# A change to a kernel

A Trainium2 kernel in raw Bass. Each change is traced through the code before it is run; then its result is given, and at the end why.

## The inputs

From the reference program:

~~~python
D_MODEL = 2048
BATCH = 1
SEQ = 256
DEPTH = 1
GRID_W = 64
D_MIX = D_MODEL
NH_A = 4
DH_A = D_MIX // 2 // NH_A
W_A = NH_A * DH_A
NH_B = 8
DH_B = (D_MIX - W_A) // NH_B
W_B = NH_B * DH_B
CHUNK = 64
WIN_ROWS_MAX = 8
WIN_COLS = 16
D_FF = ((8 * D_MODEL // 3 + 255) // 256) * 256
CONV_W = 3
N_MOD = 6
N_GATES = 4 * NH_A
IN_SIZES = (W_A, W_A, W_A, W_A, N_GATES, W_B, W_B, W_B)
IN_COLS = sum(IN_SIZES)
IN_SPLITS = tuple(int(s) for s in np.cumsum(IN_SIZES)[:-1])
EPS = 1e-6
DEPTH_2 = 2
N_MIXERS = 2
N_A = (DEPTH_2 + N_MIXERS - 1) // N_MIXERS
N_B = DEPTH_2 // N_MIXERS
NORM_EPS = 1e-6
SGU_BLOCK = 128
SGU_WIDTH = 2 * D_MODEL
SGU_GROUPS = 16
SGU_GROUP_DIM = SGU_WIDTH // SGU_GROUPS
MLA_HEADS = 16
Q_LORA_RANK = 448
KV_LORA_RANK = 512
QK_NOPE_DIM = 128
QK_ROPE_DIM = 64
V_HEAD_DIM = 128
MLA_WIDTH = MLA_HEADS * V_HEAD_DIM
ROPE_THETA = 10000.0
Q_BLOCK = 128
_drawn_inputs = setup_inputs
def setup_inputs(seed=0):
    out = dict(first_inputs(seed))
    for name, value in second_inputs(seed + 1).items():
        if name != "x":
            out[name + "_2"] = value
    return out
def setup_inputs(seed=0):
    import zlib
    import numpy as np
    out = dict(_drawn_inputs(seed))
    spreads = {}
    factors = {'g_norm1': 8.0,
     'g_head_a': 8.0,
     'rpb': 8.0,
     'g_norm2': 8.0,
     'conv_b': 8.0,
     'ada_b_2': 3.246,
     'post_g_2': 2.752,
     'sgu_norm_g_2': 6.012,
     'sgu_b_s_2': 5.077,
     'mla_q_norm_g_2': 8.0,
     'mla_kv_norm_g_2': 3.817}
    for name, (base, spread) in spreads.items():
        noise = np.random.default_rng([zlib.crc32(name.encode()), seed]).standard_normal(out[name].shape)
        drawn = base * np.exp(spread * noise) if base else spread * noise
        out[name] = __import__('jax').numpy.asarray(drawn.astype(out[name].dtype))
    for name, factor in factors.items():
        out[name] = (out[name] * factor).astype(out[name].dtype)
    return out
~~~

## The kernel

This version passes the check below. Parts that the changes do not touch are left out, as marked.

~~~python
from contextlib import ExitStack
import concourse.bass as bass
import numpy as np
from concourse import mybir
F32 = mybir.dt.float32
F32R = mybir.dt.float32r
ALU = mybir.AluOpType
ACT = mybir.ActivationFunctionType
AX = mybir.AxisListType
P = 128
D = 2048
KC = D // P
T = 256
TT = T // P
WCOLS = 512
PIECE = 2048
SLOTS = 4
# ... lines 18 to 24 stand in the diff
NH_B, DH_B = 8, 128
GRID_W, WIN_COLS = 64, 16
D_FF = 5632
FC = D_FF // P
FH = FC // 2
SGU_W = 4096
SC = SGU_W // P
# ... lines 32 to 38 stand in the diff
GROW = 36
GPAD = KC * GROW + P - GROW
# ... lines 41 to 58 stand in the diff
    _q += NPIECES[_name]
    _u += NUSES[_name]
    _h += NUSES[_name] if _name in HALVED else 0
TOTAL = _q
STAGE_OF = [(n, j) for n in STAGES for j in range(NPIECES[n])]
SH1, SC1, GA1, SH2, SC2, GA2, S0, C0, G0, S1, C1, G1 = range(12)
UNITS = 4
# ... lines 66 to 69 left out
ADA_SPANS = [("ka", 0, 16, 26), ("va", 0, 8, 14), ("qb", 0, 16, 20), ("vb", 0, 15, 16), ("w_out", 0, 13, 20),
# ... lines 71 to 83 left out
for _name, _cols in [("c", KC), ("c2", KC), ("bias", 12 * KC), ("g1", KC), ("ghead", 8), ("g2", KC),
                     ("conv", FC * 4), ("gfinal", KC), ("pre", 2 * KC), ("post", 2 * KC), ("gsgu", SC),
                     ("gq", 4), ("gkv", 4), ("bi", 1), ("bf", 1)]:
    PCOL[_name] = _n
# ... lines 88 to 91 left out
ADDED = {n: PAIRS * (i + 1) for i, n in enumerate(NORMS)}
SUMS = {n: i + 1 for i, n in enumerate(["norm1", "norm2", "final", "finalg", "post0", "pre1", "kv", "q", "post1"])}
H_NORMS = ["norm1", "norm2", "pre0", "pre1"]
A_STEPS = {("va", 7): ("scores", 0), ("qb", 1): ("mix", 0), ("qb", 3): ("norm", 0),
           ("qb", 4): ("scores", 1), ("qb", 6): ("mix", 1), ("kb", 0): ("norm", 1),
           ("kb", 1): ("scores", 2), ("kb", 3): ("mix", 2), ("kb", 5): ("norm", 2),
           ("kb", 6): ("scores", 3), ("vb", 0): ("mix", 3), ("vb", 2): ("norm", 3)}
# ... lines 99 to 106 stand in the diff
    def link(self, ins):
        ins.then_inc(self.sem, 1)
        self.count += 1
        self.eng.wait_ge(self.sem, self.count)
def build(nc, a):
    with ExitStack() as ctx:
        base = (nc.sbuf_base + 63) // 64 * 64
        cursor = [0]
        def at_(name, shape, offset, dt=F32):
            assert base + 4 * (offset + int(np.prod(shape[1:]))) <= nc.sbuf_usable_end, name
            return nc.alloc_sbuf_tensor_at(name, shape, dt, offset=base + 4 * offset)
# ... lines 118 to 121 left out
        def sem(name):
            return ctx.enter_context(nc.semaphore(name))
        x = sb("x", [P, KC, T])
        o_h = cursor[0]
# ... lines 126 to 128 left out
        w_lo = at_("w_lo", [P, SLOTS, PIECE], o_raw, F32R)
        w_hi = sb("w_hi", [P, HSLOTS, PIECE], F32R)
# ... lines 131 to 136 left out
        ident = sb("ident", [P, P])
        ones = sb("ones", [P, P])
        rstd = sb("rstd", [P, T])
        o_ssq = cursor[0]
# ... lines 141 to 146 left out
        small_m = sb("small_m", [P, 4, 4, 2])
# ... lines 148 to 159 left out
        va = work("va", [P, TT, 1024], 4096)
# ... lines 161 to 164 left out
        vb = work("vb", [P, TT, 1024], 11264)
# ... lines 166 to 193 left out
        lat_hl = work("lat_hl", [P, 8, 2 * T], 2048, F32R)
        lsq = work("lsq", [P, 8, T], 6144)
        zo = work("zo", [P, MH, T], 8192)
        y1 = work("y1", [P, KC, T], 8192)
        cst = work("cst", [P, 1152], 16384)
        turn, mask_m, cos, sin = cst[:, 0:256], cst[:, 256:640], cst[0:ROPE, 0:256], cst[0:ROPE, 640:896]
        rot, twice = cst[0:ROPE, 896:1024], cst[0:ROPE, 1024:1152]
        kr1 = work("kr1", [P, T], 13312)[0:ROPE, :]
        kro = work("kro", [P, T], 12288)
        krt = work("krt", [P, T], 12544)[0:ROPE, :]
# ... lines 204 to 211 stand in the diff
        px = [ctx.enter_context(nc.psum_tensor(f"px{b}", [P, 512], F32)) for b in range(4)]
# ... lines 213 to 218 stand in the diff
        wmask_in = sem("wmask_in")
        bias_in = sem("bias_in")
        mla_const_in = sem("mla_const_in")
        hi_ready = sem("hi_ready")
        lo_ready = sem("lo_ready")
        piece_done = sem("piece_done")
# ... lines 225 to 276 left out
        tokens_0 = sem("tokens_0")
# ... lines 278 to 301 left out
        lat_lo_ready = sem("lat_lo_ready")
# ... lines 303 to 306 left out
        m_proj = sem("m_proj")
        m_qn = sem("m_qn")
        m_rope = sem("m_rope")
        m_scores = sem("m_scores")
        m_negmax = sem("m_negmax")
        m_exp = sem("m_exp")
        m_probs = sem("m_probs")
        m_pt = sem("m_pt")
        m_ptsb = sem("m_ptsb")
        m_num = sem("m_num")
        m_gated = sem("m_gated")
        m_hi = sem("m_hi")
        o_ready = sem("o_ready")
        out_done = sem("out_done")
        slot_full = [sem(f"slot_full{s}") for s in range(SLOTS)]
        ada_full = [sem(f"ada_full{s}") for s in range(2 * ASLOTS)]
# ... lines 323 to 329 stand in the diff
            c = c + PCOL[name]
            return par[rows, c:c + 1] if isinstance(c, int) else par[rows, bass.ds(c, 1)]
        def pcols(name, n, c=0):
            return par[:, PCOL[name] + c:PCOL[name] + c + n]
        def mod(v, c):
# ... lines 335 to 338 left out
        def halves(ap, n=2):
            return ap.rearrange("p (a b) -> p a b", a=n)
        def whole(ap):
            return ap.bitcast(F32)
        def both(ap):
            return lambda c: (ap[:, c, :], ap[:, c, 0:T])
        def piece(stage, j):
            return PBASE[stage] + j
        def done(stage, c):
            return PBASE[stage] + (c + 1) * COLUMNS[stage][1]
        def bank(stage, n):
            return ring[(UBASE[stage] + n) % 3]
        def freed(stage, n):
            return bank_free[(UBASE[stage] + n) % 3], (UBASE[stage] + n) // 3 + 1
        def last_freed(stage):
            return [freed(stage, NUSES[stage] - 1 - r) for r in range(3)]
        def halved(stage, c):
# ... lines 356 to 362 stand in the diff
            sp.dma_start(par[:, :], a["par"]).then_inc(const_in, 16)
            sp.dma_start(ident[:, :], a["ident"]).then_inc(const_in, 16)
            sp.dma_start(flat(x[:, :, :]), a["x"]).then_inc(x_in, 16)
            sp.dma_start(flat(gw[:, :, :]), a["gate_w"]).then_inc(mix_const_in, 16)
            sp.dma_start(flat(mask_a[:, :, :]), a["mask_a"]).then_inc(mix_const_in, 16)
# ... lines 368 to 373 left out
            for q, (stage, j) in enumerate(STAGE_OF):
                if q >= SLOTS:
                    sp.wait_ge(piece_done, q - SLOTS + 1)
                src = a["w_in"][q] if stage in W_IN else a[stage][j]
                sp.dma_start(raw[:, q % SLOTS, 0:elems(q)], src).then_inc(slot_full[q % SLOTS], 16)
# ... lines 379 to 384 left out
        def _(pool):
            for y_, first in ((y0, 0), (y1, 4)):
                for g in range(4):
                    pool.wait_ge(y_scaled, first + g + 1)
                    c = slice(4 * g + 2, 4 * g + 4)
                    pool.tensor_tensor(x[:, c, :], x[:, c, :], y_[:, c, :], ALU.add).then_inc(x_pool, 1)
        @block.tensor
        def _(pe):
            def sums(q):
                for u in SUM_AT.get(q, ()):
                    pe.wait_ge(ada_used, u * APIECES + APIECES)
                    pe.wait_ge(unit_taken, u)
                    for c in range(UCOLS // P):
                        mm = pe.matmul(pv[:, c:c + 1], acc[:, u % 2, c * P:(c + 1) * P], ones[:, 0:1], start=True, stop=True)
                    mm.then_inc(unit_summed, 1)
            def columns(stage, c, src, need=None, late=None, order=None):
                n = UBASE[stage] + c
                dst, kc, parts = ring[n % 3], 0, COLUMNS[stage][1]
                if n >= 3:
                    pe.wait_ge(bank_free[n % 3], n // 3)
                for part in range(parts):
                    q = piece(stage, c * parts + part)
                    count = elems(q) // P
                    sums(q)
                    if late is not None:
                        late()
                    pe.wait_ge(lo_ready, q + 1)
                    wh, wl = (halves(w[:, s, 0:count * P], count) for w, s in ((w_hi, q % HSLOTS), (w_lo, q % SLOTS)))
                    for n_, k in enumerate(order or range(count)):
                        if need is not None and kc % 4 == 0:
                            need(kc // 4)
                        hl, hi = src(kc - n_ + k)
                        last = part == parts - 1 and n_ == count - 1
                        pe.matmul(dst[:, :], wh[:, k, :], hl, start=(kc == 0), stop=False, skip_group_check=True)
# ... lines 419 to 424 stand in the diff
                    q = piece(stage, 4 * blk + part)
                    sums(q)
                    if need is not None:
                        need(part)
                    pe.wait_ge(lo_ready, q + 1)
                    wh, wl = (halves(w[:, s, :], 4) for w, s in ((w_hi, q % HSLOTS), (w_lo, q % SLOTS)))
                    for tt in range(TT):
                        dst = ring[(n + tt) % 3]
                        if part == 0 and n + tt >= 3:
                            pe.wait_ge(bank_free[(n + tt) % 3], (n + tt) // 3)
# ... lines 435 to 440 left out
                        if part == 3 and tt == 0:
                            mm.then_inc(tokens_0, 1)
                    mm.then_inc(piece_done, 1)
# ... lines 444 to 453 left out
            def sum_squares(name, src=ssq, half=0):
                pe.wait_ge(sq_added if src is ssq else sqg_added, ADDED[name] if src is ssq else PAIRS)
# ... lines 456 to 462 left out
            def stage_columns(stage, need=None):
                for c in range(COLUMNS[stage][0]):
                    columns(stage, c, both(h), need if c == 0 else None)
# ... lines 466 to 471 left out
            for kc in range(KC):
                pe.wait_ge(h_ready, kc + 1)
                h_hi, h_lo = h[:, kc, 0:T], h[:, kc, T:2 * T]
                for g in range(2):
                    dst, cols = px[0][:, g * T:(g + 1) * T], slice(kc * GROW, kc * GROW + P)
# ... lines 477 to 480 left out
            def a_head_scores(hd_):
                pe.wait_ge(rows_ready, 1)
                if hd_ == 0:
                    for free, n in last_freed("qa"):
                        pe.wait_ge(free, n)
# ... lines 486 to 551 left out
            def w_in_after(part, j):
# ... lines 553 to 558 left out
                if (part, j) in A_STEPS:
                    step, k = A_STEPS[part, j]
# ... lines 561 to 571 left out
            for c in range(KC):
                columns("w_out", c, mixed, (lambda g: pe.wait_ge(mix_ready, 2 * (g + 1))) if c == 0 else None,
                        order=[*range(8, KC), *range(8)] if c == 0 else None)
            sum_squares("norm2")
            for half in range(2):
                up, down = f"w_up{half}", f"w_down{half}"
                stage_columns(up, h_needed("norm2"))
                for c in range(COLUMNS[down][0]):
                    need = (lambda g: pe.wait_ge(glu_lo_ready, half * FH + min(4 * g + 4, FH))) if c == 0 else None
# ... lines 581 to 605 left out
            for c in range(KC):
                columns("sgu_out", c, both(y), (lambda g: pe.wait_ge(y_lo_ready, 4 * (g + 1))) if c == 0 else None)
# ... lines 608 to 616 left out
            def latent_squares():
# ... lines 618 to 621 left out
                for c in range(4, 8):
                    rows = slice(0, P) if c < 7 else slice(64, P)
                    mm = pe.matmul(px[2][:, T:2 * T], ones[rows, :], lsq[rows, c, :], start=(c == 4), stop=(c == 7))
                mm.then_inc(ss_ready, 1)
            def rotated_key():
                pe.wait_ge(mla_const_in, 16)
                pe.wait_ge(vm_taken, GROUPS)
                pe.matmul(px[1][:, 0:T], rot, lat[0:ROPE, 7, :], start=True, stop=True).then_inc(kr_rot, 1)
            def doubled_key():
                pe.wait_ge(kr_ready, 1)
# ... lines 632 to 696 stand in the diff
            chain = Chain(act, act_step)
            def split(q):
                if q >= HSLOTS:
                    act.wait_ge(piece_done, q - HSLOTS + 1)
                n = elems(q)
                act.wait_ge(slot_full[q % SLOTS], (q // SLOTS + 1) * 16)
                act.activation(w_hi[:, q % HSLOTS, 0:n], raw[:, q % SLOTS, 0:n], ACT.Copy).then_inc(hi_ready, 1)
# ... lines 704 to 706 left out
            def begin(stage, j=0):
                q = piece(stage, j)
                if q + AHEAD < TOTAL:
                    split(q + AHEAD)
                for p in ADA_AT.get(q - 1, ()):
                    if p + ASLOTS < 12 * UNITS * APIECES:
                        load_ada(p + ASLOTS)
            def first_half(stage, c, dst, src=None):
                act.wait_ge(piece_done, done(stage, c))
                act.activation(dst, bank(stage, c)[:, 0:T], ACT.Copy).then_inc(half_out, 1)
            def summed(stage, c):
                act.wait_ge(*freed(stage, c))
            def squares(name, p, src):
# ... lines 720 to 722 left out
                act.activation(flat(sqt[:, :, :]), src, ACT.Square).then_inc(sq_ready, 1)
# ... lines 724 to 726 left out
            def modulate(norm, shift):
                k = H_NORMS.index(norm)
                for kc in range(KC):
                    act.wait_ge(xn_ready, k * KC + kc + 1)
                    act.activation(h[:, kc, 0:T], nt[:, kc % 4, :], ACT.Identity, bias=mod(shift, kc)).then_inc(hh_ready, 1)
# ... lines 732 to 737 left out
            act.activation(flat(gw_hi[:, :, :]), flat(gw[:, :, :]), ACT.Copy).then_inc(gw_hi_ready, 1)
# ... lines 739 to 749 left out
            act.activation(gates[0:GROW, 3, :], gates[0:GROW, 3, :], ACT.Ln, bias=1.0).then_inc(gate_exp, 1)
            def a_head_scores(hd_):
                for d in range(2):
                    r = hd_ + 32 * d
                    act.wait_ge(a_arg, 2 * hd_ + d + 1)
                    for sc in range(TT):
                        act.activation(decay[:, d, sc * T:(sc + 1) * T], decay[:, d, sc * T:(sc + 1) * T], ACT.Exp,
                                       bias=bcol[:, sc, r:r + 1])
                    act.activation(expm[:, d, :], px[1 + d][:, T:2 * T], ACT.Exp).then_inc(a_exp, 1)
# ... lines 759 to 761 left out
            def gate_out(lo, hi):
                summed("oa", hi - 1)
                act.activation(oa[:, lo:hi, :], oa[:, lo:hi, :], ACT.Sigmoid).then_inc(oa_gated, hi - lo)
# ... lines 765 to 774 left out
            def b_exponent(w):
                act.wait_ge(b_negmax, w + 1)
                j = w % 2
                for tt in range(TT):
                    ex = act.activation(s_b[j][:, tt, :], s_b[j][:, tt, :], ACT.Exp, bias=small_b[:, j, 1, tt:tt + 1],
                                        accum_out=small_b[:, j, 2, tt:tt + 1])
# ... lines 781 to 784 left out
            for part, j in W_IN_PIECES:
                dst = w_in_dst[part]
# ... lines 787 to 891 left out
            for c in range(SC):
# ... lines 893 to 896 left out
                if c < 16 and c % 2:
                    step = c // 2
                    tt = step % 4 // 2
                    act.wait_ge(v_mean, tt + 1)
                    for r in range(2):
                        part = step // 4 * 4 + (step % 2 * 2 + r)
                        sq = act.activation(stmp[:, r, :], v_sgu[:, tt, part * 512:(part + 1) * 512], ACT.Square,
                                            accum_out=stat[:, tt, part + 16:part + 17])
                    sq.then_inc(v_sq, 1)
                    act.wait_ge(v_sq, step + 1)
# ... lines 907 to 920 left out
            def y_high(c):
                act.wait_ge(y_ready, c + 1)
                act.activation(y[:, c, 0:T], ztmp[:, c % 4, :], ACT.Copy).then_inc(y_hi_ready, 1)
# ... lines 924 to 957 left out
            def gate_z(c):
                summed("mla_z", c)
                act.activation(zo[:, c, :], zo[:, c, :], ACT.Silu).then_inc(z_silu, 1)
            for c in range(MH):
                begin("mla_z", c)
                if c == 0:
                    for free, n in last_freed("lat"):
                        act.wait_ge(free, n)
# ... lines 966 to 969 left out
                first_half("mla_z", c, zo[:, c, :])
                if c in (3, 5):
                    root({3: "kv", 5: "q"}[c])
                if c == 14:
                    act.wait_ge(kr_twice, 1)
                    act.activation(kro[:, :], px[1][:, T:2 * T], ACT.Copy).then_inc(kro_ready, 1)
                if c == 7:
                    for part in range(2):
# ... lines 978 to 1008 stand in the diff
                    pair_squares("mla_out", "post1", c // 2 - 1, flat(y1[:, c - 2:c, :]))
                first_half("mla_out", c, y1[:, c, :])
            pair_squares("mla_out", "post1", PAIRS - 1, flat(y1[:, KC - 2:KC, :]))
            root("post1")
        @block.vector
        def _(dve):
            chain = Chain(dve, dve_step)
            tt_ = dve.tensor_tensor
            ts_ = dve.tensor_scalar
            stt = dve.scalar_tensor_tensor
            def split(q):
                dve.wait_ge(hi_ready, q + 1)
                n = elems(q)
                tt_(w_lo[:, q % SLOTS, 0:n], raw[:, q % SLOTS, 0:n], whole(w_hi[:, q % HSLOTS, 0:n]),
                    ALU.subtract).then_inc(lo_ready, 1)
            def add_ada(p):
                u, k = divmod(p, APIECES)
                cond, dst = 0 if u < 6 * UNITS else 1, acc[:, u % 2, :]
# ... lines 1027 to 1029 left out
                for r in range(2):
                    w, c = ada[:, p % ASLOTS, r * UCOLS:(r + 1) * UCOLS], csil[:, cond, 2 * k + r:2 * k + r + 1]
                    if k + r == 0:
                        ins = ts_(dst, w, c, None, ALU.mult)
                    else:
                        ins = stt(dst, w, c, dst, ALU.mult, ALU.add)
                    if r == 0:
                        chain.link(ins)
                ins.then_inc(ada_used, 1)
                dve.wait_ge(ada_used, p + 1)
            def take(u):
                dve.wait_ge(unit_summed, u + 1)
                bias = PCOL["bias"] + 4 * u
                tt_(mods[:, 4 * u:4 * u + 4], pv[:, 0:4], par[:, bias:bias + 4], ALU.add).then_inc(unit_taken, 1)
                dve.wait_ge(unit_taken, u + 1)
            def begin(stage, j=0, urgent=None):
                q = piece(stage, j)
                if q + AHEAD < TOTAL:
                    split(q + AHEAD)
                if urgent is not None:
                    urgent()
                for u in TAKE_AT.get(q, ()):
                    take(u)
                for p in ADA_AT.get(q, ()):
                    add_ada(p)
            def second_half(stage, c, dst):
                dve.wait_ge(half_out, halved(stage, c))
                tt_(dst, dst, bank(stage, c)[:, T:2 * T], ALU.add).then_inc(freed(stage, c)[0], 1)
            def first_piece(u, parity, k):
                dve.wait_ge(ada_full[k], u * 16 + 16)
                buf = ada[:, k, :] if k < ASLOTS else e1[:, k - ASLOTS, :]
                for r in range(2):
                    w, c = buf[:, r * UCOLS:(r + 1) * UCOLS], csil[:, 0, 2 * k + r:2 * k + r + 1]
                    dst = acc_first[:, parity, r, :]
                    if k == 0:
                        ins = ts_(dst, w, c, None, ALU.mult)
                    else:
                        dve.wait_ge(first_even if r == 0 else ada_used, u * APIECES + k)
                        ins = stt(dst, w, c, dst, ALU.mult, ALU.add)
                    ins.then_inc(first_even if r == 0 else ada_used, 1)
# ... lines 1070 to 1073 left out
            def add_squares(name, p):
                dve.wait_ge(sq_ready, p + 1 + ADDED[name] - PAIRS)
                tt_(ssq[:, :, :], ssq[:, :, :], sqt[:, :, :], ALU.add).then_inc(sq_added, 1)
            def rsqrt_mean(name, width, half=0, dst=rstd, src=ps):
                dve.wait_ge(ss_ready, SUMS[{"final": "finalg", "kv": "q"}.get(name, name)])
                ts_(rstd[:, :], src[:, half * T:(half + 1) * T], 1.0 / width, EPS, ALU.mult, ALU.add).then_inc(ms_ready, 1)
# ... lines 1080 to 1304 left out
            def mixed_group(g):
                dve.wait_ge(vm_ready, g + 1)
                bs = mixw[:, g // 2 % 2, g % 2, P:2 * P]
                for c in range(2):
                    ins = stt(halves(stmp[:, g % 2, c * T:(c + 1) * T]), halves(px[g % 4][:, c * T:(c + 1) * T]),
# ... lines 1310 to 1314 left out
            for c in range(SC):
                begin("sgu_u", c)
                second_half("sgu_u", c, gu[:, c, :])
                if c == 15:
# ... lines 1319 to 1322 left out
                    for tt in range(TT):
                        dve.wait_ge(v_std, tt + 1)
                        chain.link(dve.reciprocal(stat[:, tt, 29:30], stat[:, tt, 28:29]))
                        ts_(v_sgu[:, tt, :], v_sgu[:, tt, :], stat[:, tt, 29:30], None, ALU.mult).then_inc(v_normed, 1)
                if c >= SC - GROUPS:
                    mixed_group(c - (SC - GROUPS))
            def y_product(c):
                dve.wait_ge(z_silu, c + 1)
                tt_(ztmp[:, c % 4, :], ztmp[:, c % 4, :], gu[:, c, :], ALU.mult).then_inc(y_ready, 1)
            def y_low(c):
                dve.wait_ge(y_hi_ready, c + 1)
                tt_(y[:, c, T:2 * T], ztmp[:, c % 4, :], whole(y[:, c, 0:T]), ALU.subtract).then_inc(y_lo_ready, 1)
# ... lines 1335 to 1353 left out
            def post(stage, name, layer, gate, y_):
                chain.link(tt_(gain[:, 4, :], pcols("post", KC, layer * KC), mods[:, gate * KC:(gate + 1) * KC], ALU.mult))
                rsqrt_mean(name, D)
                for free, n in last_freed(stage):
                    dve.wait_ge(free, n)
                for p in range(PAIRS):
                    for kc in (2 * p, 2 * p + 1):
                        ins = stt(y_[:, kc, :], y_[:, kc, :], gain[:, 4, kc:kc + 1], rstd[:, :], ALU.mult, ALU.mult)
                    if p % 2:
                        ins.then_inc(y_scaled, 1)
                    else:
                        chain.link(ins)
                        xp = x[:, 2 * p:2 * p + 2, :]
                        tt_(xp, xp, y_[:, 2 * p:2 * p + 2, :], ALU.add).then_inc(x_ready, 1)
# ... lines 1368 to 1374 left out
            for c in range(MH):
                begin("mla_z", c)
                second_half("mla_z", c, zo[:, c, :])
                if c == 3:
                    rsqrt_mean("kv", KVR, 0, src=px[2])
                    for k in range(4):
                        ins = stt(lat[:, k, :], lat[:, k, :], pcol("gkv", k), rstd[:, :], ALU.mult, ALU.mult)
                    ins.then_inc(lat_normed, 1)
                    dve.wait_ge(lat_normed, 1)
                if c == 5:
                    rsqrt_mean("q", QR, 1, src=px[2])
                    for k in range(4):
                        rows = slice(0, P) if k < 3 else slice(64, P)
                        ins = stt(lat[rows, 4 + k, :], lat[rows, 4 + k, :], pcol("gq", k, rows), rstd[rows, :], ALU.mult, ALU.mult)
                    ins.then_inc(lat_normed, 1)
                    dve.wait_ge(lat_normed, 2)
                if c == 7:
                    for part in range(2):
                        k = slice(4 * part, 4 * part + 4)
                        dve.wait_ge(lat_hi_ready, part + 1)
                        tt_(lat_hl[:, k, T:2 * T], lat[:, k, :], whole(lat_hl[:, k, 0:T]), ALU.subtract).then_inc(lat_lo_ready, 1)
                if c == 11:
                    dve.wait_ge(kr_rot, 1)
# ... lines 1398 to 1433 stand in the diff
                if c and c % 2 == 0:
                    add_squares("post1", c // 2 - 1)
                second_half("mla_out", c, y1[:, c, :])
            add_squares("post1", PAIRS - 1)
            post("mla_out", "post1", 1, G1, y1)
def constants():
    f = np.float32
    t = np.arange(T)
    mask_a = np.zeros((P, 2, TT, T), f)
    for sc in range(TT):
# ... lines 1444 to 1447 left out
    lo = np.clip(c - WIN_COLS // 2, 0, GRID_W - WIN_COLS)[:, None]
# ... lines 1449 to 1469 left out
def wide_blocks(w):
    kk, n = w.shape
    w = w.reshape(kk // (4 * P), 4, P, n // WCOLS, WCOLS).transpose(3, 0, 2, 1, 4)
    return np.ascontiguousarray(w).reshape(-1, P, PIECE)
def columns_of(v):
    return np.asarray(v).reshape(-1, P).T
def lay_out(i):
# ... lines 1477 to 1481 left out
    def put(name, cols, c=0):
# ... lines 1483 to 1537 left out
    d["sgu_v"] = wide_blocks(w[:, SGU_W:2 * SGU_W])
    ws = i["sgu_w_s_2"][0].transpose(0, 2, 1)
    bs = np.broadcast_to(i["sgu_b_s_2"][0][:, None, :], (GROUPS, P, P))
    d["mix"] = np.ascontiguousarray(np.stack([ws, bs], axis=2).reshape(GROUPS // 2, 2, P, 2, P).transpose(0, 2, 1, 3, 4)).reshape(GROUPS // 2, P, 2, 2 * P)
    d["sgu_out"] = blocks(i["sgu_w_out_2"][0])
    w = i["mla_w_in_2"][0]
    cq, ckv, kr, z = w[:, :QR], w[:, QR:QR + KVR], w[:, QR + KVR:QR + KVR + ROPE], w[:, QR + KVR + ROPE:]
    d["lat"] = blocks(np.concatenate([ckv, cq[:, :384], kr, cq[:, 384:]], axis=1))
    d["mla_z"] = blocks(z)
    uq = i["mla_w_uq_2"][0]
# ... lines 1548 to 1554 stand in the diff
    return {n: np.ascontiguousarray(v, dtype=f) for n, v in d.items()}
def kernel(**inputs):
    import concourse.bacc as bacc
    from concourse.bass_utils import run_bass_kernel_spmd as run
    nc = bacc.Bacc("TRN2", target_bir_lowering=False, num_devices=1)
    arrays = {f"in_{n}": v for n, v in lay_out(inputs).items()}
# ... lines 1561 to 1564 left out
    return np.ascontiguousarray(got.reshape(P, KC, T).transpose(2, 1, 0)).reshape(1, T, D)
~~~

## The check

Each version is built for the chip and then run in the instruction-level simulator with its race detector on. The run must end, and the outputs must be finite and agree with the reference within bounds. A version can fail by a data race, a semaphore race, a deadlock, NaN or inf, wrong values, a read of memory that it has not written, or a refusal by the build. The simulator fills memory that was never written with NaN and refuses most reads of bytes that still belong to an earlier tile. The race detector takes semaphore waits and drains, with what follows from them, as order. Queue order serves between TensorE's matmuls and transposes, except in the row-tile case below; on another engine it does not order a compute instruction's write after an earlier compute instruction's read, whatever the distance. It also counts as data races, when nothing orders them, two engines on one PSUM bank and 32-partition quadrant, reads included; two matmuls from different row tiles of one tiling mode into one bank and quadrant; and two Pool instructions in which different Q7 cores both read or both write the same 16 partitions, the cores being counted from each operand's start partition. A wait on an engine's compute instruction covers its earlier compute instructions. Most reads of SBUF or PSUM bytes last written under another tensor's name are refused, padding included.

## Change 1, to the kernel above

~~~diff
--- before.py
+++ after.py
@@ -18,7 +18,7 @@
 HSLOTS = 3
 AHEAD = 2
 ASLOTS = 4
-BODY = 4
+HBANKS = 4
 EPS = 1e-6
 NEG = -1e30
 NH_A, DH_A = 4, 256
@@ -32,7 +32,7 @@
 GROUPS = 16
 MH, NOPE, ROPE, VD = 16, 128, 64, 128
 QR, KVR = 448, 512
-HEADW = NOPE + 2 * ROPE + NOPE + VD
+HEADW = NOPE + 2 * ROPE + NOPE
 SCALE_A = DH_A ** -0.5
 SCALE_B = DH_B ** -0.5
 SCALE_M = (NOPE + ROPE) ** -0.5
@@ -41,18 +41,18 @@
 COLUMNS = {"ka": (8, 1), "qa": (8, 1), "oa": (8, 1), "qb": (8, 1), "kb": (8, 1), "w_out": (16, 1),
            "w_up0": (2 * FH, 1), "w_down0": (16, 2), "w_up1": (2 * FH, 1), "w_down1": (16, 2), "sgu_u": (SC, 1),
            "sgu_z": (SC, 1), "sgu_out": (16, 2), "lat": (8, 1), "mla_z": (16, 1), "mla_out": (16, 1)}
-TOKENS = {"va": 2, "vb": 2, "sgu_v": 8}
+TOKENS = {"va": 2, "vb": 2, "sgu_v": 8, "mla_v": 4}
 HALVED = ["ka", "qa", "qb", "kb", "oa", "w_up0", "w_up1", "sgu_u", "sgu_z", "sgu_out", "lat", "mla_z", "mla_out"]
 W_IN = ["ka", "qa", "va", "qb", "kb", "vb", "oa"]
 STAGES = W_IN + ["w_out", "w_up0", "w_down0", "w_up1", "w_down1", "sgu_v", "sgu_u", "sgu_z", "sgu_out", "lat", "mla_z",
-                 "heads", "mla_out"]
+                 "mla_v", "heads", "mla_out"]
 NPIECES, NUSES, PBASE, UBASE, HBASE, TBASE, _q, _u, _h, _t = {}, {}, {}, {}, {}, {}, 0, 0, 0, 0
 for _name in STAGES:
     PBASE[_name], UBASE[_name], HBASE[_name], TBASE[_name] = _q, _u, _h, _t
     if _name in COLUMNS:
         NPIECES[_name], NUSES[_name] = COLUMNS[_name][0] * COLUMNS[_name][1], COLUMNS[_name][0]
     elif _name in TOKENS:
-        NPIECES[_name], NUSES[_name] = 4 * TOKENS[_name], TT * TOKENS[_name]
+        NPIECES[_name], NUSES[_name] = (1 if _name == "mla_v" else 4) * TOKENS[_name], TT * TOKENS[_name]
         _t += TOKENS[_name]
     else:
         NPIECES[_name], NUSES[_name] = MH, 0
@@ -99,8 +99,6 @@
 B_WAVES = {("vb", 3): 0, ("vb", 4): 1, ("vb", 5): 2, ("vb", 7): 3, ("oa", 0): 4, ("oa", 1): 5, ("oa", 2): 6, ("oa", 3): 7,
            ("oa", 4): 8, ("oa", 5): 9}
 W_IN_PIECES = [(n, j) for n in W_IN for j in range(8)]
-def head_stages(i, j):
-    return [(s, i * BODY + (j - s), (j - s) % BODY) for s in (3, 2, 1, 0) if 0 <= i * BODY + j - s < MH]
 class Chain:
     def __init__(self, eng, sem):
         self.eng, self.sem, self.count = eng, sem, 0
@@ -204,8 +202,9 @@
         hd = [work(f"hd{j}", [P, 1408], o) for j, o in enumerate((0, 6144, 13568, 14976))]
         qn = [b[:, 0:256] for b in hd]
         qr = [b[:, 256:512] for b in hd]
-        kv = [b[:, 512:1024] for b in hd]
+        kn = [b[:, 512:768] for b in hd]
         pr = [b[:, 1024:1408] for b in hd]
+        v_lat = [at_(f"v_lat{g}", [P, TT, WCOLS], o) for g, o in enumerate((o_h + 4096, o_h + 5120, o_h + 6144, o_ssq))]
         pt = [work(f"pt{j}", [P, 384], o) for j, o in enumerate((1408, 7552))] + \
              [at_(f"pt{j}", [P, 384], o_nt + 384 * (j - 2)) for j in (2, 3)]
         pm = [ctx.enter_context(nc.psum_tensor(f"pm{b}", [P, 512], F32)) for b in range(2)]
@@ -213,6 +212,7 @@
         pv = ctx.enter_context(nc.psum_tensor("pv", [P, 512], F32))
         ps = ctx.enter_context(nc.psum_tensor("ps", [P, 512], F32))
         ring = [pm[0], pm[1], ps]
+        bank_a = [ring[(UBASE["heads"] + j) % 3] for j in range(3)] + [pv]
         const_in = sem("const_in")
         x_in = sem("x_in")
         mix_const_in = sem("mix_const_in")
@@ -323,7 +323,7 @@
         mix_zeroed = sem("mix_zeroed")
         mixw_full = [sem(f"mixw_full{s}") for s in range(2)]
         bank_free = [sem(f"bank_free{b}") for b in range(3)]
-        head_free = [sem(f"head_free{j}") for j in range(4)]
+        head_free = [sem(f"head_free{j}") for j in range(HBANKS)]
         def flat(ap):
             return ap.rearrange("p a b -> p (a b)")
         def pcol(name, c, rows=slice(0, P)):
@@ -356,7 +356,7 @@
             return HBASE[stage] + c + 1
         def elems(q):
             stage, j = STAGE_OF[q]
-            return 11 * P if stage in ("w_down0", "w_down1") else PIECE
+            return {"w_down0": 11 * P, "w_down1": 11 * P, "heads": 4 * HEADW}.get(stage, PIECE)
         block = ctx.enter_context(nc.Block())
         @block.sync
         def _(sp):
@@ -419,6 +419,22 @@
                         mm = pe.matmul(dst[:, 0:T], wl[:, k, :], hi, start=False, stop=last, skip_group_check=True)
                         kc += 1
                     mm.then_inc(piece_done, 1)
+            def column_pair(stage, src, need):
+                n, q = UBASE[stage], piece(stage, 0)
+                for c in range(2):
+                    pe.wait_ge(bank_free[(n + c) % 3], (n + c) // 3)
+                    sums(q + c)
+                pe.wait_ge(lo_ready, q + 2)
+                for kc in range(KC):
+                    need(kc)
+                    hl, hi = src(kc)
+                    for c in range(2):
+                        dst = ring[(n + c) % 3]
+                        wh, wl = (halves(w[:, s, :], KC) for w, s in ((w_hi, (q + c) % HSLOTS), (w_lo, (q + c) % SLOTS)))
+                        pe.matmul(dst[:, :], wh[:, kc, :], hl, start=(kc == 0), stop=False, skip_group_check=True)
+                        mm = pe.matmul(dst[:, 0:T], wl[:, kc, :], hi, start=False, stop=(kc == KC - 1), skip_group_check=True)
+                        if kc == KC - 1:
+                            mm.then_inc(piece_done, 1)
             def tokens(stage, blk, need=None, after=None):
                 n = UBASE[stage] + TT * blk
                 for part in range(4):
@@ -632,65 +648,94 @@
                 pe.matmul(px[1][:, T:2 * T], twice, kr1, start=True, stop=True).then_inc(kr_twice, 1)
             for c in range(MH):
                 columns("mla_z", c, both(h), late={2: latent_squares, 9: rotated_key, 14: doubled_key}.get(c))
-            for free, n in last_freed("mla_z"):
-                pe.wait_ge(free, n)
+            pe.wait_ge(lat_lo_ready, 2)
+            for g in range(TOKENS["mla_v"]):
+                n, q = UBASE["mla_v"] + TT * g, piece("mla_v", g)
+                pe.wait_ge(lo_ready, q + 1)
+                wh, wl = (halves(w[:, s, :], 4) for w, s in ((w_hi, q % HSLOTS), (w_lo, q % SLOTS)))
+                for tt in range(TT):
+                    dst = ring[(n + tt) % 3]
+                    pe.wait_ge(bank_free[(n + tt) % 3], (n + tt) // 3)
+                    for kc in range(4):
+                        l_hi, l_lo = lat_hl[:, kc, tt * P:(tt + 1) * P], lat_hl[:, kc, T + tt * P:T + (tt + 1) * P]
+                        pe.matmul(dst[:, :], l_hi, wh[:, kc, :], start=(kc == 0), stop=False, skip_group_check=True)
+                        pe.matmul(dst[:, :], l_hi, wl[:, kc, :], start=False, stop=False, skip_group_check=True)
+                        mm = pe.matmul(dst[:, :], l_lo, wh[:, kc, :], start=False, stop=(kc == 3), skip_group_check=True)
+                    if tt == 0:
+                        mm.then_inc(tokens_0, 1)
+                mm.then_inc(piece_done, 1)
             pe.wait_ge(ms_ready, SUMS["q"])
             pe.wait_ge(unit_taken, 12 * UNITS)
-            pe.wait_ge(lat_lo_ready, 2)
             pe.wait_ge(kro_ready, 1)
-            for j in range(4):
-                pe.sem_inc(head_free[j], 1)
-            bank_a = [pm[0], pm[1], ps, pv]
-            def head_step(i, step):
-                for st, hn, j in head_stages(i, step):
-                    A, B = bank_a[j], px[j]
-                    if st == 0:
-                        q = piece("heads", hn)
-                        pe.wait_ge(head_free[j], i + 1)
+            def project(hn, kcs):
+                A, B, q = bank_a[hn % HBANKS], px[hn % HBANKS], piece("heads", hn)
+                wh, wl = (halves(w[:, s, 0:4 * HEADW], 4) for w, s in ((w_hi, q % HSLOTS), (w_lo, q % SLOTS)))
+                for kc in kcs:
+                    if kc == 0:
+                        if hn >= HBANKS:
+                            pe.wait_ge(head_free[hn % HBANKS], hn // HBANKS)
+                        elif hn < 3:
+                            b = (UBASE["heads"] + hn) % 3
+                            pe.wait_ge(bank_free[b], (UBASE["heads"] - 1 - b) // 3 + 1)
                         pe.wait_ge(lo_ready, q + 1)
-                        wh, wl = (halves(w[:, s, 0:4 * HEADW], 4) for w, s in ((w_hi, q % HSLOTS), (w_lo, q % SLOTS)))
-                        for kc in range(4):
-                            first, last = kc == 0, kc == 3
-                            for dst, lo, c in ((A[:, 0:T], 0, 4 + kc), (A[:, T:2 * T], NOPE, 4 + kc),
-                                               (B[:, 0:T], NOPE + 2 * ROPE, kc)):
-                                cols = slice(lo, lo + P)
-                                pe.matmul(dst, wh[:, kc, cols], lat_hl[:, c, 0:T], start=(first and lo != NOPE), stop=False,
-                                          skip_group_check=True)
-                                pe.matmul(dst, wh[:, kc, cols], lat_hl[:, c, T:2 * T], start=False, stop=False, skip_group_check=True)
-                                pe.matmul(dst, wl[:, kc, cols], lat_hl[:, c, 0:T], start=False, stop=last, skip_group_check=True)
-                            for tt in range(TT):
-                                dst, vc = B[:, T + tt * P:T + (tt + 1) * P], slice(HEADW - VD, HEADW)
-                                l_hi, l_lo = lat_hl[:, kc, tt * P:(tt + 1) * P], lat_hl[:, kc, T + tt * P:T + (tt + 1) * P]
-                                pe.matmul(dst, l_hi, wh[:, kc, vc], start=False, stop=False, skip_group_check=True)
-                                pe.matmul(dst, l_hi, wl[:, kc, vc], start=False, stop=False, skip_group_check=True)
-                                mm = pe.matmul(dst, l_lo, wh[:, kc, vc], start=False, stop=last, skip_group_check=True)
+                    for dst, lo, c in ((A[:, 0:T], 0, 4 + kc), (A[:, T:2 * T], NOPE, 4 + kc), (B[:, 0:T], NOPE + 2 * ROPE, kc)):
+                        cols = slice(lo, lo + P)
+                        pe.matmul(dst, wh[:, kc, cols], lat_hl[:, c, 0:T], start=(kc == 0 and lo != NOPE), stop=False,
+                                  skip_group_check=True)
+                        pe.matmul(dst, wh[:, kc, cols], lat_hl[:, c, T:2 * T], start=False, stop=False, skip_group_check=True)
+                        mm = pe.matmul(dst, wl[:, kc, cols], lat_hl[:, c, 0:T], start=False, stop=(kc == 3), skip_group_check=True)
+                    if kc == 3:
                         mm.then_inc(piece_done, 1)
-                    elif st == 1:
-                        pe.wait_ge(m_proj, hn + 1)
-                        pe.wait_ge(m_rope, hn + 1)
-                        for lo, tt in ((0, 0), (P, 1)):
-                            keys = P * (tt + 1)
-                            pe.matmul(A[:, lo:lo + keys], qn[j][:, tt * P:(tt + 1) * P], kv[j][:, 0:keys],
-                                      start=True, stop=False)
-                            mm = pe.matmul(A[:, lo:lo + keys], qr[j][:, tt * P:(tt + 1) * P], kro[:, 0:keys],
-                                           start=False, stop=True)
-                        mm.then_inc(m_scores, 1)
-                    elif st == 2:
-                        pe.wait_ge(m_probs, hn + 1)
-                        for lo in (0, P, 2 * P):
-                            mm = pe.transpose(B[:, lo:lo + P], pr[j][:, lo:lo + P], ident[:, :])
-                        mm.then_inc(m_pt, 1)
-                    else:
-                        pe.wait_ge(m_ptsb, hn + 1)
-                        pe.matmul(A[:, 0:T], kv[j][:, T:T + P], pt[j][:, 0:T], start=True, stop=False, skip_group_check=True)
-                        pe.matmul(A[:, P:T], kv[j][:, T + P:2 * T], pt[j][:, T:T + P], start=False, stop=True,
-                                  skip_group_check=True).then_inc(m_num, 1)
-            for i in range(MH // BODY + 1):
-                for j in range(BODY):
-                    head_step(i, j)
-            for j in range(4):
-                pe.wait_ge(head_free[j], MH // BODY + 1)
-            stage_columns("mla_out", lambda g: pe.wait_ge(o_ready, 4 * (g + 1)))
+            def scores(hn):
+                j = hn % HBANKS
+                A = bank_a[j]
+                pe.wait_ge(m_proj, hn + 1)
+                pe.wait_ge(m_rope, hn + 1)
+                for lo, tt in ((0, 0), (P, 1)):
+                    keys = P * (tt + 1)
+                    pe.matmul(A[:, lo:lo + keys], qn[j][:, tt * P:(tt + 1) * P], kn[j][:, 0:keys], start=True, stop=False)
+                    mm = pe.matmul(A[:, lo:lo + keys], qr[j][:, tt * P:(tt + 1) * P], kro[:, 0:keys], start=False, stop=True)
+                mm.then_inc(m_scores, 1)
+            def transposes(hn):
+                j = hn % HBANKS
+                pe.wait_ge(m_probs, hn + 1)
+                for lo in (0, P, 2 * P):
+                    mm = pe.transpose(px[j][:, lo:lo + P], pr[j][:, lo:lo + P], ident[:, :])
+                mm.then_inc(m_pt, 1)
+            def values(hn):
+                j = hn % HBANKS
+                A, v, cols = bank_a[j], v_lat[hn // 4], slice(hn % 4 * VD, hn % 4 * VD + VD)
+                pe.wait_ge(m_ptsb, hn + 1)
+                pe.matmul(A[:, 0:T], v[:, 0, cols], pt[j][:, 0:T], start=True, stop=False, skip_group_check=True)
+                pe.matmul(A[:, P:T], v[:, 1, cols], pt[j][:, T:T + P], start=False, stop=True,
+                          skip_group_check=True).then_inc(m_num, 1)
+            for s in range(MH):
+                project(s, (0,))
+                if s >= 3:
+                    values(s - 3)
+                if s >= 1:
+                    scores(s - 1)
+                project(s, (1, 2))
+                if s >= 2:
+                    transposes(s - 2)
+                project(s, (3,))
+            values(MH - 3)
+            scores(MH - 1)
+            for j in range(2):
+                pe.wait_ge(head_free[j], MH // HBANKS)
+            def last_heads(kc):
+                if kc == 1:
+                    transposes(MH - 2)
+                if kc == 4:
+                    values(MH - 2)
+                if kc == 6:
+                    transposes(MH - 1)
+                if kc == 8:
+                    values(MH - 1)
+                pe.wait_ge(o_ready, kc + 1)
+            column_pair("mla_out", both(h), last_heads)
+            for c in range(2, KC):
+                columns("mla_out", c, both(h))
             sum_squares("post1")
         @block.scalar
         def _(act):
@@ -978,31 +1023,47 @@
                         act.wait_ge(lat_normed, part + 1)
                         act.activation(lat_hl[:, 4 * part:4 * part + 4, 0:T], lat[:, 4 * part:4 * part + 4, :], ACT.Copy).then_inc(lat_hi_ready, 1)
             gate_z(MH - 1)
-            def head_step(i, step):
-                for st, hn, j in head_stages(i, step):
-                    A, B = [pm[0], pm[1], ps, pv][j], px[j]
-                    if st == 0:
-                        begin("heads", hn)
-                        act.wait_ge(piece_done, piece("heads", hn + 1))
-                        act.activation(qn[j], A[:, 0:T], ACT.Copy).then_inc(m_qn, 1)
-                        act.activation(kv[j], B[:, :], ACT.Copy).then_inc(m_proj, 1)
-                    elif st == 1:
-                        act.wait_ge(m_negmax, hn + 1)
-                        for lo, tt in ((0, 0), (P, 1)):
-                            keys = P * (tt + 1)
-                            ex = act.activation(pr[j][:, lo:lo + keys], pr[j][:, lo:lo + keys], ACT.Exp,
-                                                bias=small_m[:, j, 1, tt:tt + 1], accum_out=small_m[:, j, 2, tt:tt + 1])
-                        ex.then_inc(m_exp, 1)
-                    elif st == 2:
-                        act.wait_ge(m_pt, hn + 1)
-                        act.activation(pt[j][:, :], B[:, 0:3 * P], ACT.Copy).then_inc(m_ptsb, 1)
-                for st, hn, j in head_stages(i, step):
-                    if st == 3:
-                        act.wait_ge(head_free[j], i + 1)
-                        act.activation(h[:, hn, 0:T], zo[:, hn, :], ACT.Copy).then_inc(m_hi, 1)
-            for i in range(MH // BODY + 1):
-                for j in range(BODY):
-                    head_step(i, j)
+            for g in range(TOKENS["mla_v"]):
+                begin("mla_v", g)
+                for tt in range(TT):
+                    if tt == 0:
+                        act.wait_ge(tokens_0, TBASE["mla_v"] + g + 1)
+                    else:
+                        act.wait_ge(piece_done, piece("mla_v", g + 1))
+                    act.activation(v_lat[g][:, tt, :], bank("mla_v", TT * g + tt)[:, :], ACT.Copy).then_inc(freed("mla_v", TT * g + tt)[0], 1)
+            def projected(hn):
+                j = hn % HBANKS
+                act.wait_ge(piece_done, piece("heads", hn + 1))
+                act.activation(qn[j], bank_a[j][:, 0:T], ACT.Copy).then_inc(m_qn, 1)
+                act.activation(kn[j], px[j][:, 0:T], ACT.Copy).then_inc(m_proj, 1)
+            def head_high(hn):
+                act.wait_ge(head_free[hn % HBANKS], hn // HBANKS + 1)
+                act.activation(h[:, hn, 0:T], zo[:, hn, :], ACT.Copy).then_inc(m_hi, 1)
+            def exponents(hn):
+                j = hn % HBANKS
+                act.wait_ge(m_negmax, hn + 1)
+                for lo, tt in ((0, 0), (P, 1)):
+                    keys = P * (tt + 1)
+                    ex = act.activation(pr[j][:, lo:lo + keys], pr[j][:, lo:lo + keys], ACT.Exp, bias=small_m[:, j, 1, tt:tt + 1],
+                                        accum_out=small_m[:, j, 2, tt:tt + 1])
+                ex.then_inc(m_exp, 1)
+            def turned(hn):
+                j = hn % HBANKS
+                act.wait_ge(m_pt, hn + 1)
+                act.activation(pt[j][:, :], px[j][:, 0:3 * P], ACT.Copy).then_inc(m_ptsb, 1)
+            for s in range(MH + 3):
+                if 1 <= s <= MH:
+                    projected(s - 1)
+                if s < MH:
+                    begin("heads", s)
+                if 3 <= s < MH + 2:
+                    head_high(s - 3)
+                if 1 <= s <= MH:
+                    exponents(s - 1)
+                if 2 <= s < MH + 2:
+                    turned(s - 2)
+            for hn in (MH - 2, MH - 1):
+                head_high(hn)
             for c in range(KC):
                 begin("mla_out", c)
                 if c and c % 2 == 0:
@@ -1398,36 +1459,47 @@
                     tt_(krt, px[1][0:ROPE, 0:T], sin, ALU.mult)
                     chain.link(tt_(kr1, lat[0:ROPE, 7, :], cos, ALU.mult))
                     tt_(kr1, kr1, krt, ALU.add).then_inc(kr_ready, 1)
-            def head_step(i, step):
-                for st, hn, j in head_stages(i, step):
-                    A, B = [pm[0], pm[1], ps, pv][j], px[j]
-                    if st == 0:
-                        begin("heads", hn)
-                        dve.wait_ge(m_qn, hn + 1)
-                        tt_(qr[j], A[:, T:2 * T], turn, ALU.mult).then_inc(m_rope, 1)
-                    elif st == 1:
-                        dve.wait_ge(m_scores, hn + 1)
-                        chain.link(stt(pr[j], A[:, 0:3 * P], SCALE_M, mask_m, ALU.mult, ALU.add))
-                        dve.tensor_reduce(small_m[:, j, 0, 0:1], pr[j][:, 0:P], AX.X, ALU.max)
-                        chain.link(dve.tensor_reduce(small_m[:, j, 0, 1:2], pr[j][:, P:3 * P], AX.X, ALU.max))
-                        ts_(small_m[:, j, 1, :], small_m[:, j, 0, :], -1.0, None, ALU.mult).then_inc(m_negmax, 1)
-                        dve.wait_ge(m_exp, hn + 1)
-                        chain.link(dve.reciprocal(small_m[:, j, 3, :], small_m[:, j, 2, :]))
-                        for lo, tt in ((0, 0), (P, 1)):
-                            keys = P * (tt + 1)
-                            ins = ts_(pr[j][:, lo:lo + keys], pr[j][:, lo:lo + keys], small_m[:, j, 3, tt:tt + 1], None, ALU.mult)
-                        ins.then_inc(m_probs, 1)
-                    elif st == 3:
-                        dve.wait_ge(m_num, hn + 1)
-                        zc = zo[:, hn, :]
-                        tt_(zc, zc, A[:, 0:T], ALU.mult).then_inc(head_free[j], 1)
-                for st, hn, j in head_stages(i, step):
-                    if st == 3:
-                        dve.wait_ge(m_hi, hn + 1)
-                        tt_(h[:, hn, T:2 * T], zo[:, hn, :], whole(h[:, hn, 0:T]), ALU.subtract).then_inc(o_ready, 1)
-            for i in range(MH // BODY + 1):
-                for j in range(BODY):
-                    head_step(i, j)
+            for g in range(TOKENS["mla_v"]):
+                begin("mla_v", g)
+            def rope_products(hn):
+                j = hn % HBANKS
+                dve.wait_ge(m_qn, hn + 1)
+                tt_(qr[j], bank_a[j][:, T:2 * T], turn, ALU.mult).then_inc(m_rope, 1)
+            def head_out(hn):
+                j = hn % HBANKS
+                dve.wait_ge(m_num, hn + 1)
+                tt_(zo[:, hn, :], zo[:, hn, :], bank_a[j][:, 0:T], ALU.mult).then_inc(head_free[j], 1)
+            def head_low(hn):
+                dve.wait_ge(m_hi, hn + 1)
+                tt_(h[:, hn, T:2 * T], zo[:, hn, :], whole(h[:, hn, 0:T]), ALU.subtract).then_inc(o_ready, 1)
+            def maxima(hn):
+                j = hn % HBANKS
+                dve.wait_ge(m_scores, hn + 1)
+                chain.link(stt(pr[j], bank_a[j][:, 0:3 * P], SCALE_M, mask_m, ALU.mult, ALU.add))
+                dve.tensor_reduce(small_m[:, j, 0, 0:1], pr[j][:, 0:P], AX.X, ALU.max)
+                chain.link(dve.tensor_reduce(small_m[:, j, 0, 1:2], pr[j][:, P:3 * P], AX.X, ALU.max))
+                ts_(small_m[:, j, 1, :], small_m[:, j, 0, :], -1.0, None, ALU.mult).then_inc(m_negmax, 1)
+            def probabilities(hn):
+                j = hn % HBANKS
+                dve.wait_ge(m_exp, hn + 1)
+                chain.link(dve.reciprocal(small_m[:, j, 3, :], small_m[:, j, 2, :]))
+                for lo, tt in ((0, 0), (P, 1)):
+                    keys = P * (tt + 1)
+                    ins = ts_(pr[j][:, lo:lo + keys], pr[j][:, lo:lo + keys], small_m[:, j, 3, tt:tt + 1], None, ALU.mult)
+                ins.then_inc(m_probs, 1)
+            for s in range(MH + 3):
+                if 1 <= s <= MH:
+                    rope_products(s - 1)
+                if s >= 3:
+                    head_out(s - 3)
+                if 1 <= s <= MH:
+                    maxima(s - 1)
+                if s < MH:
+                    begin("heads", s)
+                if 1 <= s <= MH:
+                    probabilities(s - 1)
+                if s >= 3:
+                    head_low(s - 3)
             clear_squares()
             for c in range(KC):
                 begin("mla_out", c)
@@ -1548,7 +1620,9 @@
     uq = np.concatenate([uq[:384], np.zeros((64, uq.shape[1]), f), uq[384:]])
     uq = uq.reshape(512, MH, NOPE + ROPE)
     swapped = np.concatenate([uq[:, :, NOPE + ROPE // 2:], uq[:, :, NOPE:NOPE + ROPE // 2]], axis=2)
-    head = np.concatenate([uq, swapped, i["mla_w_ukv_2"][0].reshape(512, MH, 256)], axis=2)
+    ukv = i["mla_w_ukv_2"][0].reshape(512, MH, 256)
+    d["mla_v"] = wide_blocks(ukv[:, :, NOPE:].reshape(512, MH * VD))
+    head = np.concatenate([uq, swapped, ukv[:, :, :NOPE]], axis=2)
     heads = head.reshape(4, P, MH, HEADW).transpose(2, 1, 0, 3).reshape(MH, P, -1)
     d["heads"] = heads
     d["mla_out"] = blocks(i["mla_w_out_2"][0])
~~~

### Trace

**Step 1. The hunks, in order.**
- `BODY` becomes `HBANKS = 4`; `HEADW` falls from 512 to 384; `head_stages` goes.
- Stage `mla_v` is added to `TOKENS` and `STAGES`: 4 pieces, 8 ring uses.
- `kv` becomes `kn = b[:, 512:768]`; `v_lat` is four [P, 2, 512] tensors, three over `h` and one at `o_ssq`.
- `bank_a` is now shared: three ring banks plus `pv`.
- `elems` gives 4 * 384 = 1536 for "heads".
- PE: `column_pair`; the `mla_v` loop; `project`, `scores`, `transposes`, `values`; `last_heads` inside mla_out's first two columns.
- ScalarE: `mla_v` evacuation, then a loop over s in 0..18, then two trailing `head_high` calls.
- VectorE: `mla_v` begins, then a loop over s in 0..18.
- Host: `mla_v` from `wide_blocks`, and a narrower `head`.

**Step 2. Indices and shapes.** UBASE sums: W_IN 48, w_out 64, w_up0 108, w_down0 124, w_up1 168, w_down1 184, sgu_v 200, sgu_u 232, sgu_z 264, sgu_out 280, lat 288, mla_z 304. So UBASE is 304 for `mla_v` and 312 for both `heads` and `mla_out`. 312 % 3 = 0, so `bank_a` = [pm0, pm1, ps, pv].
Host `head` is 192 + 64 + 128 = 384 wide, and `project` reads columns 0, 128 and 256 of it, which matches. `wide_blocks` on 512 x 2048 gives 4 pieces of [P, 2048]; head hn sits in block hn // 4 at column hn % 4 * 128, as `values` slices it. These agree.

**Step 3. Ring counts for `mla_v`.** Does the wait `bank_free[(n + tt) % 3] >= (n + tt) // 3` suit n = 304? Bank 1 had uses 1, 4, ..., 301, which is 101 uses, and the wait is 101. ScalarE increments after each copy. Its `tokens_0` wait is TBASE 12 + g + 1, and PE adds one per g. Closed.
For heads 0, 1, 2 the wait is (311 - b) // 3 + 1 = 104 for each b; bank 0 has uses 0..309, bank 1 uses 1..310 and bank 2 uses 2..311, each 104. Closed.
`pv` is covered by `unit_taken`, px1 by `kr_ready` and `kro_ready`, px2 by `ms_ready`, px0 and px3 by the `vm_taken` wait in `rotated_key`.

**Step 4. PSUM inside the head pipeline.** At a middle trip s = 8, PE writes `bank_a[0]` and px0 (project 8), `bank_a[1]` (values 5), `bank_a[3]` (scores 7) and px2 (transposes 6). These are separate banks, so one group's `start` cannot clear another's bits; the Trainium skill's PSUM page says the clear covers the whole 2 KiB bank. Within A, the `lo == 0` matmul starts and `lo == NOPE` does not, so the second half overwrites cleared bits.
Reuse of bank 0 by head 8 waits `head_free[0] >= 2` (heads 0 and 4). px0 was last read by `turned(4)`, and `values(4)` waited on `m_ptsb`. ScalarE's `qn` copy and VectorE's `qr` read share bank A, but VectorE waits `m_qn`. Clean.

**Step 5. `v_lat` over `h`.** `v_lat[0]` covers h chunks 8 and 9, `v_lat[1]` 10 and 11, `v_lat[2]` 12 and 13. The first write waits `tokens_0`, behind every mla_z matmul. `head_high(8)` waits for head_free of head 8, hence `values(8)`, which is behind `values(3)`. `head_high(12)` likewise follows `values(11)`. Before mla_out reads one of these chunks, that chunk is rewritten under the name `h`. The tensors at `o_ssq` stand in left-out lines; its bytes are not judged here.

**Step 6. Deadlock at the tail.** `column_pair` waits `lo_ready` for mla_out pieces 0 and 1, which `begin("heads", 14)` and `begin("heads", 15)` split. Splitting piece 1 needs head 14's piece done, which PE finishes in trip 14. At kc = 1 PE issues `transposes(14)`, at 4 `values(14)`, at 6 `transposes(15)`, at 8 `values(15)`, and the `o_ready` waits before kc = 8 ask at most 8, from heads 0..7. No cycle appears.
ps for column 2 (n = 314) waits only bank_free[2] >= 104, but `o_ready >= 16` precedes it and VectorE's `head_out(14)` is before that increment. Closed.

**Step 7. ScalarE's head loop, counting `head_high`.** The lines are `if 3 <= s < MH + 2: head_high(s - 3)` and afterwards `for hn in (MH - 2, MH - 1): head_high(hn)`. With MH = 16 the condition is 3 <= s < 18. First trip s = 3 gives head 0; a middle trip s = 10 gives head 7; the last, s = 17, gives head 14. The trailing loop then gives heads 14 and 15. Is head 14 done twice? Yes: the loop covers 0..14 and the tail repeats 14. `m_hi` gets 17 increments for 16 heads.

**Step 8. What the repeat meets.** Count `m_hi`: the call at s = 17 makes it 15, the repeated head 14 makes it 16, head 15 makes it 17.
VectorE at s = 17 runs `head_low(14)`: it waits `m_hi >= 15` and reads `h[:, 14, 0:T]`. ScalarE after s = 17 has only waited `m_pt >= 16` in `turned(15)` and `head_free[2] >= 4`, already met. Does either put `head_low(14)` before the second write? `m_pt` 16 comes from `transposes(15)`, which waits `m_probs` 16 (VectorE trip s = 16) and, through `last_heads`, `o_ready` up to 6. None reaches `o_ready` 15. So ScalarE's second write of `h[:, 14, 0:T]` is unordered against VectorE's read. Equal bytes do not order it.
PE's reads of `h[:, 14, :]` at kc = 14 follow `o_ready >= 15` only, so they too are unordered against that write.

**Step 9. Head 15.** VectorE at s = 18 runs `head_low(15)` on `m_hi >= 16`. The repeated head 14 supplies 16, so the read of `h[:, 15, 0:T]` may precede `head_high(15)`, whose increment is the 17th. That is a second unordered pair, and it could use stale mla_z input as the high half. PE's read of chunk 15 waits only `o_ready >= 16`, so it inherits the same gap.
All `m_hi` increments come from ScalarE in its queue order, so this is chiefly a memory race, not a mix of incrementing engines.

**Step 10. Remaining places.** VectorE's loop bounds: `head_out` and `head_low` run s = 3..18, heads 0..15 once. `rope_products`, `maxima` and `probabilities` run heads 0..15 once. `turned` covers 2 <= s < 18, heads 0..15 once. `projected` and `exponents` cover 0..15. Only `head_high` is miscounted.

**Step 11. Weighing.** The build should accept the shapes, and no deadlock shows. The unordered accesses of h chunks 14 and 15 exist on every schedule, because no wait orders them; wrong values would be a later and schedule-dependent consequence. The forecast is a data race on `h` between ScalarE's repeated `head_high(14)` and VectorE's `head_low(14)`, or their neighbours.

Verdict before the run: it fails with a data race (chance of passing: 4 in 100).

### Result

The version failed with a data race.

~~~text
RaceCondition: Single-core race (core 0)
WRITE(h_50) without proper synchronization with prior op READ(h_50) which is DVE instruction #2399, but this WRITE is only synchronized with DVE instructions through #2398.
Prior Instruction I-23982 : DVE TensorTensor wait:S[m_hi]>=15 out=[dt.float32r@h_50_set+7424:[[8192, 128], [1, 256]]] in=[dt.float32@zo_112_set+3584:[[4096, 128], [1, 256]], dt.float32@h_50_set+7168:[[8192, 128], [1, 256]]] op=AluOpType.subtract  update:S[o_ready]++1
Current Instruction I-18663 : ACT Activation wait:S[head_free2]>=4 out=[dt.float32r@h_50_set+7168:[[8192, 128], [1, 256]]] in=[dt.float32@zo_112_set+3584:[[4096, 128], [1, 256]], 0, 1, 0] func=ActivationFunctionType.Copy  update:S[m_hi]++1
~~~

## Trying a fix

Steps 7 and 8 found it. The message's WRITE is ScalarE's repeated `head_high(14)` (`head_free2` >= 4, `h_50` offset 7168 = 14 * 512); the prior READ is VectorE's `head_low(14)` behind `m_hi` >= 15. The tail loop should give only head 15, which also restores step 9's count.

~~~diff
--- before.py
+++ after.py
@@ -1063,6 +1063,5 @@
                 if 2 <= s < MH + 2:
                     turned(s - 2)
-            for hn in (MH - 2, MH - 1):
-                head_high(hn)
+            head_high(MH - 1)
             for c in range(KC):
                 begin("mla_out", c)
~~~

Each head is now written once, so `m_hi` ends at 16 and `head_low(15)` waits for the real head 15. `head_high(14)` in trip 17 needs `values(14)`, which comes at kc = 4, before `transposes(15)` at kc = 6, so the order with `turned(15)` closes no cycle. The remaining risk is a second fault in mla_out or in left-out lines around `o_ssq`, which the race may have hidden; the printed waits suggest none. Chance of passing: 90 in 100.

The patched version passed the check.

The pass confirms that one `head_high` call per head closes the race and that nothing else in this version fails the check; the patched version was not run on a chip. It cures the fault: the surplus write is gone and no wait was added. It gives up no overlap and no part of the change, and the printed code shows no other place to mend.

## Why change 1 failed

A wait such as `act.wait_ge(head_free[hn % HBANKS], hn // HBANKS + 1)` orders a copy after `head_out`, and nothing orders it after the `head_low` that follows. So, with these waits, a chunk of `h` may be written once per head only, and `m_hi >= hn + 1` means that head hn is copied only while each head adds one. Before the change, the guard `0 <= i * BODY + j - s < MH` in `head_stages` gave each head its stage 3 once, with no trailing loop.

On a chip the repeat rewrites chunk 14 with the same bytes, but it also lets `head_low(15)` pass at `m_hi >= 16` before head 15's copy. The code has nothing else ordering them, and the skill's overview calls unsynced concurrent access a real hazard; wrong values there are likely, not run.

The trace in hindsight. The forecast was right. Steps 7 and 8 decided it: the count of `head_high` calls, then the missing order against `head_low(14)`. Step 9's second pair, head 15, is not in the message; the patched version lacks it, since head 15's copy is the 16th increment there.

Steps 3 and 5 rested partly on left-out lines; the pass of the patched version supports them in the simulator.

To carry over. When a pipelined loop is rewritten with guards and a trailing loop, list which indices each covers and check that every index runs once. A repeat without a wait for the readers can rewrite data already released to them, and its increment shifts the semaphore count for the next index unless the waits allow for it.
